# A change to a kernel

A Trainium2 kernel in raw Bass. Each change is traced through the code before it is run; then its result is given, and at the end why.

## The inputs

From the reference program:

~~~python
D_MODEL = 2048
BATCH = 1
SEQ = 1024
DEPTH = 1
CHUNK = 64
D_MIX = D_MODEL
EPS = 1e-6
A_WIDTH = D_MIX // 4
A_GROUPS = 4
A_GDIM = A_WIDTH // A_GROUPS
A_BLOCK = 128
B_HEAD_DIM = 64
B_HEADS = (D_MIX // 2) // B_HEAD_DIM
B_KV_HEADS = 4
B_GQA = B_HEADS // B_KV_HEADS
B_WIDTH = B_HEADS * B_HEAD_DIM
B_KV_WIDTH = B_KV_HEADS * B_HEAD_DIM
WINDOW = 128
WIN_CHUNKS = WINDOW // CHUNK
BAND = WIN_CHUNKS * CHUNK
C_WIDTH = D_MIX - A_WIDTH - B_WIDTH
POOL_SIZES = (2, 4, 8, 16)
C_GROUPS = 4
C_GDIM = C_WIDTH // C_GROUPS
REL_BUCKETS = 32
REL_MAX_DIST = 128
IN_SIZES = (A_WIDTH, A_WIDTH, A_WIDTH,
            B_WIDTH, B_KV_WIDTH, B_KV_WIDTH, B_WIDTH,
            C_WIDTH, C_WIDTH)
D_IN = A_WIDTH * 3 + B_WIDTH * 2 + B_KV_WIDTH * 2 + C_WIDTH * 2
kernel_name = "hybrid_gmlp_swa_pool_streaming_encoder"
_drawn_inputs = setup_inputs
def setup_inputs(seed: int = 0) -> dict:
    key = jax.random.key(seed)
    ks = jax.random.split(key, 13)
    f32 = jnp.float32
    n = lambda k, shape: jax.random.normal(k, shape, dtype=f32)
    return {
        "x": n(ks[0], (BATCH, SEQ, D_MODEL)),
        "norm_g": 1.0 + 0.1 * n(ks[1], (DEPTH, D_MODEL)),
        "w_in": n(ks[2], (DEPTH, D_MODEL, D_IN)) * D_MODEL ** -0.5,
        "a_ln_g": 1.0 + 0.1 * n(ks[3], (DEPTH, A_WIDTH)),
        "a_ln_b": 0.1 * n(ks[4], (DEPTH, A_WIDTH)),
        "a_w_s": n(ks[5], (DEPTH, A_GROUPS, A_BLOCK, A_BLOCK)) * A_BLOCK ** -0.5,
        "a_b_s": 1.0 + 0.1 * n(ks[6], (DEPTH, A_GROUPS, A_BLOCK)),
        "b_sinks": n(ks[7], (DEPTH, B_HEADS)),
        "rel_bias": 0.5 * n(ks[8], (REL_BUCKETS, B_HEADS)),
        "c_w_pool": n(ks[9], (DEPTH, C_GROUPS, C_GDIM, C_GDIM)) * C_GDIM ** -0.5,
        "c_scale": 1.0 + 0.1 * n(ks[10], (DEPTH, C_WIDTH)),
        "w_out": n(ks[11], (DEPTH, D_MIX, D_MODEL)) * D_MIX ** -0.5,
        "final_g": 1.0 + 0.1 * n(ks[12], (D_MODEL,)),
    }
def setup_inputs(seed=0):
    import zlib
    import numpy as np
    out = dict(_drawn_inputs(seed))
    spreads = {}
    factors = {'a_ln_g': 3.791,
     'a_ln_b': 3.707,
     'a_b_s': 2.991,
     'b_sinks': 33.159,
     'rel_bias': 3.246,
     'c_scale': 2.752}
    for name, (base, spread) in spreads.items():
        noise = np.random.default_rng([zlib.crc32(name.encode()), seed]).standard_normal(out[name].shape)
        drawn = base * np.exp(spread * noise) if base else spread * noise
        out[name] = __import__('jax').numpy.asarray(drawn.astype(out[name].dtype))
    for name, factor in factors.items():
        out[name] = (out[name] * factor).astype(out[name].dtype)
    return out
~~~

## The kernel

This version passes the check below. Parts that the changes do not touch are left out, as marked.

~~~python
import math
from contextlib import ExitStack
import numpy as np
import concourse.bass as bass
from concourse import mybir
ALU = mybir.AluOpType
ACT = mybir.ActivationFunctionType
AX = mybir.AxisListType
F32 = mybir.dt.float32
F32R = mybir.dt.float32r
P = 128
SEQ, D = 1024, 2048
# ... lines 13 to 15 left out
KT = D // P
# ... lines 17 to 26 left out
PAIRS = 7
PAIR_F, PAIR_TA, PAIR_TB, PAIR_C, PAIR_A, PAIR_O = range(6)
PRODUCTS = 7
STEPS = 2 * PRODUCTS
CHUNKS = PAIRS * STEPS
TOTAL = CHUNKS
# ... lines 33 to 41 left out
def step(p, g):
    return STEPS * p + g
# ... lines 44 to 60 left out
    for before in range(p):
# ... lines 62 to 64 left out
    return 16 * (n - (1 if BUFS[p][role] == BUFS[0][0] else 0))
ADDS = ({Q_A11: 0, Q_A12: 0, Q_S3: 0, Q_S2: 1, Q_S1: 2, Q_S4: 1, Q_A22: 1},) + tuple(
    {Q_A12: 1 if p >= PAIR_O or not early(p) else 0, Q_A11: 1 if early(p) else 0, Q_S2: 1, Q_S1: 2,
     Q_S4: 1, Q_S3: 2 if early(p) else 1, Q_A22: 1} for p in range(1, PAIRS))
def added(p, q, st):
    n = sum(ST * sum(ADDS[b].values()) for b in range(p))
    for k in ORDERS[p]:
        if k == q:
            return n + ADDS[p][q] * (st + 1)
        n += ST * ADDS[p][k]
def first_copies(p, st):
    return ST * sum(1 for b in range(p) if early(b) and b < PAIR_O) + st + 1
def p1_copies(p, st):
    return ST * sum(1 if early(b) else 2 for b in range(p)) + (1 if early(p) else 2) * (st + 1)
def u_copies(p, st):
    return ST * sum(1 for b in range(p) if early(b)) + st + 1
PIECES = 32
PIECE_AT = tuple(step(PAIR_TA, 8) + m for m in range(16)) + tuple(step(PAIR_TB, 11) + m for m in range(16))
PIECE_OF = {t: m for m, t in enumerate(PIECE_AT)}
def piece(m):
    return m // 16, m // 8 % 2, 4 * (m // 16) + m % 8 // 2, m % 2
POOL_AT = step(PAIR_A, 0)
POOL_UNITS = ((0, 0), (0, 1), (1, 0), (1, 1), (0, 2), (0, 3), (1, 2), (1, 3))
SCALE_A22 = {4: (0, 1, 2, 3), 5: (4, 5, 6, 7)}
SUM_S3 = {3: (0, 1, 2, 3), 4: (4, 5, 6, 7)}
SUM_S2 = {5: (0, 1, 2, 3), 6: (4, 5, 6, 7)}
# ... lines 91 to 107 stand in the diff
    return STEPS + n
M_ORDER = (0, 1, 2, 3, 4, 5, 6, 7, 12, 13, 14, 15, 9, 11, 8, 10)
JOBS = (
    (s2(13), "m", 0, (0,)), (s2(15), "m", 1, (1,)), (s2(17), "m", 2, (0,)), (s2(19), "m", 3, (1,)),
    (s2(23), "s", 0, (0, 1)), (s2(25), "t", 0, (0,)), (s2(27), "s", 1, (0, 1)), (s2(29), "t", 1, (0,)),
    (s2(30), "m", 4, (1,)), (s2(32), "m", 5, (0,)), (s2(34), "m", 6, (1,)), (s2(36), "m", 7, (0,)),
    (s2(39), "s", 2, (0, 1)), (s2(41), "t", 2, (0,)), (s2(44), "s", 3, (0, 1)), (s2(46), "t", 3, (0,)),
    (s2(46), "m", 8, (1,)), (s2(48), "m", 9, (0,)), (s2(48), "m", 10, (1,)), (s2(49), "m", 11, (4,)),
    (s2(50), "s", 4, (0, 5)), (s2(51), "t", 4, (1,)), (s2(53), "m", 12, (2,)), (s2(53), "m", 13, (3,)),
    (s2(54), "s", 5, (0, 5)), (s2(55), "t", 5, (1,)), (s2(55), "m", 14, (4,)), (s2(55), "m", 15, (2,)),
    (s2(56), "s", 6, (3, 5)), (s2(57), "t", 6, (0,)), (s2(57), "s", 7, (1, 4)), (s2(58), "t", 7, (2,)))
STAGES = 6
ITEMS = {"m": 1, "s": 3, "t": 2}
def stage_table():
    stored, table, items, sums = [0] * STAGES, {}, 0, 0
    for t, kind, i, pairs in JOBS:
        before = tuple(stored)
        if kind == "m":
            stored[pairs[0]] += 16
        elif kind == "s":
            stored[pairs[0]] += 16
            stored[pairs[1]] += 4 * 16
        else:
            stored[pairs[0]] += 4 * 16
        table[kind, i] = (before, tuple(stored), items, sums)
        items += ITEMS[kind]
# ... lines 134 to 149 left out
def build(nc, x, x_t, w_b, norm_g, ln_g, ln_b, w_s, b_s, sinks, rel_bias, one_hot, inv_count, w_pool,
# ... lines 151 to 157 left out
    with ExitStack() as ctx:
# ... lines 159 to 162 left out
        def place(name, shape, dt=F32, offset=None):
            size = 4 * int(np.prod(shape[1:]))
            if offset is None:
                offset = at[0]
                at[0] += size
            assert offset % 32 == 0 and offset + size <= base + 4 * arena_floats, name
            return nc.alloc_sbuf_tensor_at(name, shape, dt, offset=offset)
# ... lines 170 to 173 left out
        def sem(name):
            return ctx.enter_context(nc.semaphore(name))
        kb = 2048
        at_op = at[0]
        at[0] += 32 * kb
        at_raw = at[0]
        at[0] += 8 * kb
        w_hi = place("w_hi", [P, 2, GW], F32R)
        w_lo = place("w_lo", [P, 2, GW], F32R)
        at_ring = at[0]
        s_ring = place("s_ring", [P, S_SLOTS, 2, HS], F32R)
        at_x1 = at[0]
        at[0] += 8 * kb
        at_va = at[0]
        at[0] += 4 * kb
        at_ln = at[0]
        ln_g_sb = place("ln_g_sb", [P, 512])
        ln_b_sb = place("ln_b_sb", [P, 512])
        w_s_sb = place("w_s_sb", [P, 4, P])
        b_s_sb = place("b_s_sb", [P, 4, P])
        at_k = at[0]
        k_hi = place("k_hi", [P, CHUNK + SEQ], F32R)
        k_lo = place("k_lo", [P, CHUNK + SEQ], F32R)
        at_v = at[0]
        v = place("v", [P, HALVES * ST, P])
        at_vp = at[0]
        v_prev = place("v_prev", [P, HALVES * ST, P])
        at_bias = at[0]
        bias = place("bias", [P, 8, P])
        at_q = at[0]
        q_hi = place("q_hi", [P, HS], F32R)
        at_probs = at[0]
        probs = place("probs", [P, HIST + HS])
        at_pt = at[0]
        probs_t = place("probs_t", [P, HS])
        rstd_row = [place(f"rstd_row{h}", [P, HS]) for h in range(HALVES)]
        diagonal = [row[:].rearrange("p (t i) -> p t i", t=ST) for row in rstd_row]
        at_stage = at[0]
        stage = place("stage", [P, 4, HS], F32R)
        stage_b = place("stage_b", [P, 4, HS], F32R, offset=at_raw)
        k2_hi = place("k2_hi", [P, HS], F32R, offset=at_probs)
        k2_lo = place("k2_lo", [P, HS], F32R, offset=at_pt)
        v2 = place("v2", [P, ST, P], offset=at_q)
        Wb = [[place(f"w_b{b}{c}", [P, GW], offset=at_op + (16 * c + 4 * b) * kb) for c in range(2)] for b in range(3)]
        def quad(name, offset):
            return place(name, [P, 4, HS], offset=offset)
        at_a = (at_op + 12 * kb, at_op + 28 * kb, at_x1, at_x1 + 4 * kb)
        at_b = (at_raw, at_raw + 4 * kb, at_va, at_ln)
        y11 = [quad("kv11", at_b[0]), quad("ta11", at_a[0]), quad("tb11", at_b[0]), quad("tc11", at_a[3]), quad("tg11", at_b[2]),
               quad("o11", at_a[1]), quad("u11", at_b[0])]
        y12 = [quad("va12", at_b[1]), quad("ta12", at_a[1]), quad("tb12", at_b[1]), quad("tc12", at_a[1]), quad("tg12", at_k),
               quad("o12", at_a[0]), quad("u12", at_b[1])]
        y21 = [quad("kv21", at_b[2]), quad("ta21", at_a[2]), quad("tb21", at_b[2]), quad("tc21", at_a[2]), quad("tg21", at_v),
               quad("o21", at_a[3]), quad("u21", at_b[2])]
        y22 = [quad("va22", at_stage), quad("ta22", at_a[3]), quad("tb22", at_b[3]), quad("tc22", at_a[0]), quad("tg22", at_bias),
               quad("o22", at_a[2]), quad("u22", at_b[3])]
        x_quads = {"a11": [quad(f"xa{h}", at_x1 + 4 * h * kb) for h in range(2)],
                   "a12": [quad(f"xb{h}", at_a[h]) for h in range(2)],
                   "a21": [quad("xc0", at_ln), quad("xc1", at_k + 8 * kb)],
# ... lines 233 to 239 stand in the diff
        stage_c = place("stage_c", [P, 4, HS], F32R, offset=at_b[3])
        stages = (stage[:, 0:2, :], stage[:, 2:4, :], stage_b[:, 0:2, :], stage_b[:, 2:4, :],
                  stage_c[:, 0:2, :], stage_c[:, 2:4, :])
        q_tiles = ((y11[PAIR_TA], y21[PAIR_TA]), (y12[PAIR_TB], y22[PAIR_TB]))
        q_lo = tuple(tuple(place(f"q_lo{b}{h}", [P, 4, HS], F32R, offset=at_q_lo) for h, at_q_lo in enumerate(pair))
                     for b, pair in enumerate(((at_a[0], at_a[2]), (at_b[1], at_b[3]))))
        q_gates = ((y12[PAIR_TA], y22[PAIR_TA]), (y11[PAIR_TB], y21[PAIR_TB]))
        q_from = (((PAIR_TA, Q_A11), (PAIR_TA, Q_A22)), ((PAIR_TB, Q_S4), (PAIR_TB, Q_S1)))
        c_out = (y11[PAIR_C], y21[PAIR_C])
        pool_src = (y12[PAIR_C], y22[PAIR_C])
        a_out = (y12[PAIR_A], y22[PAIR_A])
        pool_x = place("pool_x", [P, HIST + HS], offset=at_raw)
        pool_a = place("pool_a", [P, HIST + HS], offset=at_raw + 4 * 528)
        pool_b = place("pool_b", [P, HIST + HS], offset=at_raw + 8 * 528)
        aux = place("aux", [P, HS], offset=at_q)
        mixed_0 = place("mixed_0", [P, 4, HS], offset=at_a[1])
        mixed_1 = place("mixed_1", [P, 4, HS], offset=at_b[1])
        final_g_sb = place("final_g_sb", [P, D], offset=at_v)
        residual = place("residual", [P, ST, 512], offset=at_stage)
        norm_g_sb = sb("norm_g_sb", [P, KT])
        minus_g_sb = sb("minus_g_sb", [P, KT])
        sink_sb = sb("sink_sb", [P, HEADS])
        rel_sb = sb("rel_sb", [REL_BUCKETS, HEADS])
        one_hot_sb = sb("one_hot_sb", [REL_BUCKETS, REL])
        table_sb = sb("table_sb", [HEADS, REL])
        inv_sb = sb("inv_sb", [P, 4, HIST])
# ... lines 266 to 302 left out
            q, i = FIRST[n // 2], 4 * (n % 2) + k
            return q, i, s_ring[:, i, 0, :], s_ring[:, i, 1, :]
        def sum_tiles(r):
            first, second = ((y11[PAIR_TA], y21[PAIR_TA]), (y12[PAIR_TB], y22[PAIR_TB]), c_out, a_out)[r // 2]
            j = 2 * (r % 2)
            return first[:, j, :], first[:, j + 1, :], second[:, j, :], second[:, j + 1, :]
        def m_tile(n):
            kt = M_ORDER[n]
            return (y11[PAIR_TA], y12[PAIR_TB], a_out[0], c_out[0])[kt // 4][:, kt % 4, :]
        def stage_pairs(kind, i):
            for t, k, n, pairs in JOBS:
                if k == kind and n == i:
                    return tuple(stages[pair] for pair in pairs)
        T = [psum(f"t_bank{i}") for i in range(2)]
        N = [psum(f"n_bank{i}") for i in range(4)]
        e_banks = ctx.enter_context(nc.psum_tensor("e_bank", [P, 2, 512], F32))
        E = [e_banks[:, i, :] for i in range(2)]
        PT_bank, O_bank = T[0], T[1]
        SGU_BANKS = ((E[0], E[1], E[0], E[1]), (T[0], T[1], E[0], E[1]))
        act_warm = sem("act_warm")
        first_loaded = [sem(f"first_loaded{i}") for i in range(8)]
        hi_done, lo_done, group_done = sem("hi_done"), sem("lo_done"), sem("group_done")
        norm_g_loaded = sem("norm_g_loaded")
        a11_loaded = [sem(f"a11_loaded{i}") for i in range(KB)]
        a12_loaded, a21_loaded, a22_loaded = ([sem(f"{a}_loaded{h}") for h in range(2)] for a in ("a12", "a21", "a22"))
        bank_done = [sem(f"bank_done{i}") for i in range(ST)]
        f_hi_done, f_lo_done = sem("f_hi_done"), sem("f_lo_done")
# ... lines 330 to 336 stand in the diff
        table_made = sem("table_made")
        root_done, rstd_done, diagonal_made = sem("root_done"), sem("rstd_done"), sem("diagonal_made")
        rows_made, rows_copied = sem("rows_made"), sem("rows_copied")
        k_scaled, k_turned, v_evac, va_evac = sem("k_scaled"), sem("k_turned"), sem("v_evac"), sem("va_evac")
        k_hi_done, k_lo_done = sem("k_hi_done"), sem("k_lo_done")
        k2_saved, v2_saved, k2_loaded, v2_loaded = sem("k2_saved"), sem("v2_saved"), sem("k2_loaded"), sem("v2_loaded")
        v_ready = sem("v_ready")
        ln_var, ln_root, ln_done = sem("ln_var"), sem("ln_root"), sem("ln_done")
        q_hi_done, q_lo_done = sem("q_hi_done"), sem("q_lo_done")
        s_ready, shifted, exp_done, p_ready = sem("s_ready"), sem("shifted"), sem("exp_done"), sem("p_ready")
        sink_set, scaled = sem("sink_set"), sem("scaled")
        pt_ready, pt_evac, o_ready, o_evac = sem("pt_ready"), sem("pt_evac"), sem("o_ready"), sem("o_evac")
        sgu_ready, mixed_done = sem("sgu_ready"), sem("mixed_done")
        mixed_saved, mixed_loaded = sem("mixed_saved"), [sem(f"mixed_loaded{h}") for h in range(HALVES)]
        sums_made, s_hi_done, s_lo_done = sem("sums_made"), sem("s_hi_done"), sem("s_lo_done")
        stored = [sem(f"stored{i}") for i in range(STAGES)]
        s_loaded = [sem(f"s_loaded{i}") for i in range(S_SLOTS)]
        s_free = sem("s_free")
        w_loaded = [[sem(f"w_loaded{b}{c}") for c in range(2)] for b in range(3)]
        w_summed, y11_summed, y21_summed = sem("w_summed"), sem("y11_summed"), sem("y21_summed")
        first_copied, p1_copied, u_copied = sem("first_copied"), sem("p1_copied"), sem("u_copied")
        y_added = sem("y_added")
        y_scaled_t, y_gated = sem("y_scaled_t"), sem("y_gated")
        pool_in, pool_ready, c_done, a_done = sem("pool_in"), sem("pool_ready"), sem("c_done"), sem("a_done")
        first_res_loaded, res_loaded, res_added = sem("first_res_loaded"), sem("res_loaded"), sem("res_added")
        final_g_loaded = sem("final_g_loaded")
        ssq_done, y_weighed, ssq_summed = sem("ssq_done"), sem("y_weighed"), sem("ssq_summed")
# ... lines 364 to 366 left out
        def w_source(J):
            p, j = divmod(J, STEPS)
            return Wb[BUFS[p][ROLE[p][j // 2]]][j % 2]
        def wait_weights(eng, J, part):
# ... lines 371 to 373 left out
            p, j = divmod(J, STEPS)
# ... lines 375 to 379 left out
        def wait_stored(eng, kind, i, after=True, pairs=range(STAGES)):
            for pair in pairs:
                count = STORED[kind, i][1 if after else 0][pair]
                if count > 0:
                    eng.wait_ge(stored[pair], count)
        def job_pairs(kind, i):
            for t, k, n, pairs in JOBS:
                if k == kind and n == i:
                    return pairs
        block = ctx.enter_context(nc.Block())
        @block.sync
        def _(sp):
            def load_first(n, part):
                sp.dma_start(Wb[BUFS[0][0]][n][:, 512 * part:512 * part + 512],
                             w_b[0, FIRST_BLOCKS[0][0], n, :, 512 * part:512 * part + 512]
                             ).then_inc(first_loaded[4 * n + part], 16)
            def load_a11(r):
                sp.dma_start(a11[r][:], x_t[0, r]).then_inc(a11_loaded[r], 16)
            def load_quad(name, h, done):
                half, k0 = {"a12": (0, KB), "a21": (1, 0), "a22": (1, KB)}[name]
                sp.dma_start(x_quads[name][h][:], x_t[half, k0 + 4 * h:k0 + 4 * h + 4].rearrange("k p s -> p k s")
                             ).then_inc(done[h], 16)
            def save_first(n):
                for k in range(4):
                    q, i, hi, lo = first_slot(n, k)
                    sp.wait_ge(f_lo_done, first_index(n, k))
                    sp.dma_start(x_parts[q, i].rearrange("p h s -> p (h s)"),
                                 s_ring[:, i, :, :].bitcast(F32).rearrange("p h s -> p (h s)")).then_inc(f_saved[i], 16)
# ... lines 408 to 418 stand in the diff
                for dst, src in ((rel_sb[:], rel_bias), (one_hot_sb[:], one_hot), (sink_sb[:], rows(sinks, HEADS)),
                                 (inv_sb[:].rearrange("p g i -> p (g i)"), rows(inv_count, 4 * HIST)),
                                 (w_pool_sb[:].rearrange("p g i -> p (g i)"), w_pool), (c_scale_sb[:], c_scale)):
                    sp.dma_start(dst, src).then_inc(consts_loaded, 16)
            def load_layer_constants():
                sp.wait_ge(rows_squared, 4)
                for dst, src in ((ln_g_sb[:], rows(ln_g, 512)), (ln_b_sb[:], rows(ln_b, 512)),
                                 (w_s_sb[:].rearrange("p g i -> p (g i)"), w_s),
                                 (b_s_sb[:].rearrange("p g i -> p (g i)"), rows(b_s, 512))):
                    sp.dma_start(dst, src).then_inc(ln_loaded, 16)
            def save_table():
                sp.wait_ge(table_copied, 1)
                sp.dma_start(table.rearrange("q h r -> h q r"),
                             table_sb[:].unsqueeze(1).broadcast_to([HEADS, CHUNK, REL])).then_inc(table_stored, 16)
            def save_keys_values(half):
                sp.wait_ge(k_lo_done, 2 * half + 2)
                for part, src in ((0, k2_hi), (1, k2_lo)):
                    sp.dma_start(k_second[part, :, HS * half:HS * half + HS], src[:].bitcast(F32)
                                 ).then_inc(k2_saved, 16)
                sp.wait_ge(v_evac, 2 * ST * (half + 1))
                sp.dma_start(v_second[:, ST * half:ST * half + ST, :], v2[:]).then_inc(v2_saved, 16)
            def save_mixed(half):
                sp.wait_ge(mixed_done, 4 * half + 4)
                sp.dma_start(mixed_dram[half], va[half][:]).then_inc(mixed_saved, 16)
            def save_split(part, slot, lo, done):
                sp.dma_start(part[:, 0, :], slot.bitcast(F32)).then_inc(done, 16)
# ... lines 445 to 474 left out
            def load_s(n):
                p, j = divmod(n, STEPS)
                q = ORDERS[p][j // 2]
                parts = x_parts if p < PAIR_O else m_parts
                if n == STEPS * PAIR_O:
                    wait_stored(sp, "m", 7)
                if n == STEPS * PAIR_O + 1:
                    wait_stored(sp, "m", 13)
                if n == STEPS * PAIR_O + 3:
                    wait_stored(sp, "m", 15)
                if n == STEPS * PAIR_O + 4:
                    wait_stored(sp, "t", 3)
                if n == STEPS * PAIR_O + 5:
                    wait_stored(sp, "t", 7)
                for k in range(4):
                    b = 4 * n + k
                    if k < 3:
                        sp.wait_ge(s_free, 3 * (n - 2) + k + 1)
                    else:
                        sp.wait_ge(group_done, n - 2 + 1)
                    if n < STEPS + 2:
                        sp.wait_ge(f_saved[b % S_SLOTS], 16 * PRODUCTS)
                    sp.dma_start(s_ring[:, b % S_SLOTS, :, :].bitcast(F32).rearrange("p h s -> p (h s)"),
                                 parts[q, 4 * (j % 2) + k].rearrange("p h s -> p (h s)")
                                 ).then_inc(s_loaded[b % S_SLOTS], 16)
            def load_w(buf, p, block_of, c):
                sp.dma_start(Wb[buf][c][:], w_b[p, block_of, c]).then_inc(w_loaded[buf][c], 16)
            def split_done(n):
                sp.wait_ge(lo_done, split_index(n, split_parts(n) - 1) + 1)
            def sums_done(p, count):
                sp.wait_ge(w_summed, 8 * p + count)
            def pair_loads(n):
                p, j = divmod(n, STEPS)
                first, second, third = BUFS[p]
                following = p + 1 < PAIRS
                for c in range(2):
                    if p == PAIR_F:
                        if j == 1 + c:
                            split_done(2 + c)
                            load_w(second, p, B22, c)
                        if j == 8 + c:
                            sums_done(p, 5 + c)
                            load_w(first, p, B22, c)
                            split_done(n)
                            load_w(third, p, B21, c)
                        if j == 10 + c:
                            sums_done(p, 7 + c)
                            load_w(third, p + 1, FIRST_BLOCKS[p + 1][0], c)
# ... lines 523 to 530 stand in the diff
                            split_done(n)
                            load_w(first, p, B22, c)
                        if j == 6 + c:
                            split_done(n)
                            load_w(third, p, B12, c)
                        if j == 9 + c:
                            sums_done(p, 5 + c)
                            load_w(first, p, B21, c)
                        if following and j == 10 + c:
                            split_done(n)
                            load_w(third, p + 1, FIRST_BLOCKS[p + 1][0], c)
                        if following and j == 11 + c:
                            sums_done(p, 7 + c)
                            load_w(first, p + 1, FIRST_BLOCKS[p + 1][1], c)
                        if following and j == 12 + c:
                            split_done(n)
                            load_w(second, p + 1, FIRST_BLOCKS[p + 1][2], c)
                    else:
                        if j == 8 + c:
                            split_done(n)
                            load_w(third, p, B21, c)
                        if following and j == 6 + c:
                            split_done(n)
                            load_w(second, p + 1, FIRST_BLOCKS[p + 1][0], c)
                        if following and j == 11 + c:
                            sums_done(p, 7 + c)
                            load_w(third, p + 1, FIRST_BLOCKS[p + 1][1], c)
                        if following and j == 12 + c:
                            split_done(n)
# ... lines 560 to 581 left out
            def result_loads(n):
                p, j = divmod(n, STEPS)
                if n == STEPS * PAIR_A + 5:
# ... lines 585 to 589 left out
                if n == STEPS * PAIR_A + 7:
# ... lines 591 to 594 left out
                if n == STEPS * PAIR_A + 13:
                    sp.wait_ge(a_done, 1)
                    sp.dma_start(y11[PAIR_O][:], x_rows(0, 0)).then_inc(first_res_loaded, 16)
                if n == STEPS * PAIR_O + 2:
                    sp.wait_ge(a_done, 2)
                    sp.dma_start(final_g_sb[:], rows(final_g, D)).then_inc(final_g_loaded, 16)
                if n == STEPS * PAIR_O + 8:
                    sp.dma_start(y11[PAIR_O + 1][:], x_rows(0, 2)).then_inc(first_res_loaded, 16)
                if p >= PAIR_O:
                    i = 3 * (p - PAIR_O)
                    for k, (at_step, m, c) in enumerate(((6, 0, 1), (9, 1, 1), (12, 1, 0))):
                        if j == at_step:
                            if i + k > 0:
                                sp.wait_ge(res_added, i + k)
                            sp.dma_start(residual[:], x_rows(m, 2 * (p - PAIR_O) + c)).then_inc(res_loaded, 16)
            load_first(0, 0)
            sp.dma_start(norm_g_sb[:], norm_g).then_inc(norm_g_loaded, 16)
            load_a11(0)
            for r in range(1, KB):
                load_first(r // 4, r % 4)
                load_a11(r)
            second, third = BUFS[0][1:]
            load_w(second, 0, FIRST_BLOCKS[0][1], 0)
            load_quad("a12", 0, a12_loaded)
            save_first(0)
            load_w(second, 0, FIRST_BLOCKS[0][1], 1)
            load_quad("a12", 1, a12_loaded)
            for n in range(CHUNKS):
                J = n
                save_jobs(J)
                if n < STEPS - 1:
                    save_first(n + 1)
# ... lines 627 to 634 stand in the diff
                    load_quad("a21", 1, a21_loaded)
                    load_quad("a22", 0, a22_loaded)
                if n == 2:
                    load_quad("a22", 1, a22_loaded)
                if n == 5:
                    load_constants()
                if n == AT_TABLE + 2:
                    save_table()
                if n == 14:
                    load_layer_constants()
# ... lines 645 to 651 stand in the diff
                        save_keys_values(half)
                    if n == AT_SGU[half][1] + 2:
                        save_mixed(half)
                if J == PIECE_AT[15] + 1:
# ... lines 656 to 663 stand in the diff
                                              (2, y11[PAIR_O + 1], y_normed, 4), (3, y12[PAIR_O + 1], y_normed, 8)):
                        sp.wait_ge(done, count)
                        sp.dma_start(out[0:HS, 512 * c:512 * c + 512].rearrange("(t r) d -> r t d", t=ST), y[:]
                                     ).then_inc(y_stored, 16)
            for st in range(ST):
                s0 = HS + P * st
                for c, y, done, count in ((3, y22[PAIR_O + 1], y_normed, 8 + 2 * st + 1),
                                          (0, y21[PAIR_O], y_scaled, 8 + 2 * st + 1),
                                          (2, y21[PAIR_O + 1], y_normed, 8 + 2 * st + 2),
                                          (1, y22[PAIR_O], y_scaled, 8 + 2 * st + 2)):
                    sp.wait_ge(done, count)
                    sp.dma_start(out[s0:s0 + P, 512 * c:512 * c + 512], y[:, st, :]).then_inc(y_stored, 16)
            sp.wait_ge(y_stored, 16 * (4 + 4 * ST))
        @block.gpsimd
        def _(pool):
            settled = [0]
            def settle(ins):
                settled[0] += 1
                ins.then_inc(pool_settled, 1)
                pool.wait_ge(pool_settled, settled[0])
            pool.memset(ones[:], 1.0).then_inc(consts_set, 1)
            pool.memset(eps_sb[:], EPS).then_inc(consts_set, 1)
            settle(pool.memset(ident[:], 0.0))
            pool.affine_select(out=ident[:], in_=ident[:], compare_op=ALU.not_equal, fill=1.0, base=0,
                               pattern=[[-1, P]], channel_multiplier=1).then_inc(consts_set, 1)
            pool.wait_ge(consts_loaded, 16 * 6)
# ... lines 690 to 697 left out
        def _(sc):
# ... lines 699 to 704 left out
            def square_piece(p, q):
                y, m, c = {Q_A11: (y11, 0, 0), Q_S4: (y12, 0, 1), Q_S3: (y22, 1, 1), Q_A22: (y21, 1, 0)}[q]
                k = {Q_S4: 1, Q_S3: 2, Q_A22: 3}.get(q)
# ... lines 708 to 712 left out
            def finish_first():
                sc.wait_ge(ssq_summed, 1)
                sc.activation(root_y[0][:], ssq_sum[0][:], ACT.Sqrt, bias=eps_sb[:], scale=1.0 / D
# ... lines 716 to 726 left out
            def second_root(st, n, count):
                sc.wait_ge(ssq_summed, count)
                sc.activation(root_y[1][:, st:st + n], ssq_sum[1][:, st:st + n], ACT.Sqrt, bias=eps_sb[:], scale=1.0 / D
# ... lines 730 to 743 left out
                q, i, hi, lo = first_slot(n, k)
                src, scale = first_source(q, i)
                if q == Q_A12:
                    sc.wait_ge(a12_loaded[i // 4], 16)
                elif q == Q_A11:
                    sc.wait_ge(a11_loaded[i], 16)
                elif q == Q_S2:
                    sc.wait_ge(s2_made, i + 1)
                elif q == Q_S1:
                    sc.wait_ge(s1_made, i + 1)
                elif q == Q_S4:
                    sc.wait_ge(s4_made, i + 1)
                elif q == Q_S3:
                    sc.wait_ge(s3_made, i + 1)
                else:
                    sc.wait_ge(a22_scaled, i + 1)
                if n >= 2:
                    if k < 3:
                        sc.wait_ge(s_free, 3 * (n - 2) + k + 1)
                    else:
                        sc.wait_ge(group_done, n - 2 + 1)
                    sc.wait_ge(f_saved[i], 16 * (n // 2))
                if scale is None:
                    sc.activation(hi, src[:], ACT.Copy).then_inc(f_hi_done, 1)
                else:
                    sc.activation(hi, src[:], ACT.Copy, scale=scale).then_inc(f_hi_done, 1)
            def scale_a22(r):
# ... lines 771 to 777 stand in the diff
                sc.wait_ge(consts_set, 3)
                sc.wait_ge(rows_squared, ST * (half + 1))
                sc.activation(root_row[:, half, :], ssq_x[:, ST * half:ST * half + ST], ACT.Sqrt, bias=eps_sb[:],
                              scale=1.0 / D).then_inc(root_done, 1)
            def copy_rows(half):
                sc.wait_ge(rows_made, half + 1)
                sc.activation(rstd_row[half][:], E[1], ACT.Copy).then_inc(rows_copied, 1)
            def keys_values(half):
                sc.wait_ge(rstd_done, half + 1)
                sc.wait_ge(f_lo_done, 4 * STEPS)
                if half == 1:
                    sc.wait_ge(v2_saved, 16)
                for st in range(ST):
                    if half == 0:
                        sc.wait_ge(y11_summed, st + 1)
                    else:
                        sc.wait_ge(y_added, added(PAIR_F, Q_A22, st))
                    scale, y = rstd_col[:, half, st:st + 1], kv[half][:, st, :]
                    sc.activation(y[:, 0:2 * P], y[:, 0:2 * P], ACT.Copy, scale=scale).then_inc(k_scaled, 1)
                    sc.activation(v[:, ST * half + st, :], y[:, 2 * P:3 * P], ACT.Copy, scale=scale).then_inc(v_evac, 1)
                    sc.activation(v2[:, st, :], y[:, 3 * P:4 * P], ACT.Copy, scale=scale).then_inc(v_evac, 1)
            def keys_hi(half):
                for pair, dst in ((0, k_hi[:, CHUNK + HS * half:CHUNK + HS * half + HS]), (1, k2_hi[:])):
                    sc.wait_ge(k_turned, 2 * half + pair + 1)
                    if pair == 1 and half == 1:
                        sc.wait_ge(k2_saved, 32)
                    sc.activation(dst, T[pair][:], ACT.Copy).then_inc(k_hi_done, 1)
# ... lines 805 to 856 left out
            def copy_first(p, sts):
                if p == PAIR_TA:
                    sc.wait_ge(f_lo_done, 4 * STEPS)
# ... lines 860 to 882 left out
            def copy_u(p, sts):
                if p == PAIR_TA:
                    sc.wait_ge(rows_squared, ROW_TILES)
# ... lines 886 to 894 left out
            def copies_of(J, before):
                pp, jj = divmod(J - 1 if before else J, STEPS)
# ... lines 897 to 941 left out
            for J in range(TOTAL):
                p, j = divmod(J, STEPS)
                if 0 < J < 2 * STEPS:
# ... lines 945 to 951 left out
                for r in SCALE_A22.get(J, ()):
                    scale_a22(r)
                if 0 < J < STEPS - 1:
                    for k in range(4):
                        first_hi(J + 1, k)
                for t in ROWS_SQUARED.get(J, ()):
# ... lines 958 to 961 left out
                for half in range(HALVES):
                    if J == AT_ROOT[half]:
                        row_roots(half)
                    if J == AT_TURN[half] + 1:
                        keys_hi(half)
                    if J == AT_ROWS[half] + 1:
                        copy_rows(half)
                    if J == AT_KV[half]:
                        keys_values(half)
                    if J == AT_GELU[half]:
                        va_out(half)
                    if J == AT_STATS[half]:
# ... lines 974 to 980 left out
                was_p, was_j = divmod(J - 1, STEPS)
                if J >= 2 * STEPS:
# ... lines 983 to 1011 left out
        def _(ve):
# ... lines 1013 to 1124 left out
            def weight_sums(n):
                p, j = divmod(n, STEPS)
# ... lines 1127 to 1161 left out
            def first_of_y22(p):
                if p == PAIR_TA:
                    ve.wait_ge(rows_squared, ROW_TILES)
# ... lines 1165 to 1298 left out
            def softmax_scores(m):
# ... lines 1300 to 1308 left out
                for c in range(2):
                    rows = slice(64 * c, 64 * c + 64)
                    for tl in range(2):
                        at, t = 256 * tl + 64 * c, 2 * tp + tl
                        last = ve.scalar_tensor_tensor(
                            out=logits[rows, 2 * tl:2 * tl + 2, 0:P], in0=e_banks[rows, :, at:at + P],
                            scalar=score_scale[rows, half, t:t + 1], in1=bias[rows, 2 * (i % 4):2 * (i % 4) + 2, :],
# ... lines 1316 to 1370 left out
            for n in range(CHUNKS):
                J = n
                p, j = divmod(n, STEPS)
# ... lines 1374 to 1380 left out
                if 0 < n < STEPS - 1:
                    if n <= 8:
                        weight_sums(n)
                    for r in SUM_S3.get(n, ()):
                        sum_s3(r)
                    for r in SUM_S2.get(n, ()):
                        sum_s2(r)
                    for r in SUM_S1.get(n, ()):
                        sum_s1(r)
                    for r in SUM_S4.get(n, ()):
                        sum_s4(r)
                    split_lo(J + 1)
                    for k in range(4):
                        first_lo(n + 1, k)
                if n == 5:
                    for st in range(ST):
                        sum_y11(st)
                if n == 8:
                    for st in range(ST):
                        sum_y21(st)
                if J - 1 in PIECE_OF:
                    softmax_scores(PIECE_OF[J - 1])
                if STEPS <= J + 1 < TOTAL:
                    split_lo(J + 1)
                if J in PIECE_OF and PIECE_OF[J] % 2 == 0:
                    query_lo(PIECE_OF[J])
                for k, gate in enumerate(GATES):
                    if J == gate[0]:
                        scale_rows(k)
                if J - 3 in PIECE_OF:
                    values_out(PIECE_OF[J - 3])
                if J - 1 in PIECE_OF:
# ... lines 1413 to 1419 stand in the diff
                    settle(ve.memset(w_s_sb[64:128, :, 0:64], 0.0))
                for half in range(HALVES):
                    if J == AT_ROOT[half]:
                        row_norms(half)
                    if J == AT_TURN[half] + 1:
                        keys_lo(half)
                    if J == AT_STATS[half]:
                        layer_stats(half)
                    if J == AT_NORM[half][0]:
                        layer_roots(half)
                        layer_norm(half, 0)
                        layer_norm(half, 1)
                    if J == AT_NORM[half][1]:
                        layer_norm(half, 2)
                        layer_norm(half, 3)
                    for k in range(2):
                        if J == AT_SGU[half][k] + 1:
                            mixed(half, 2 * k)
                            mixed(half, 2 * k + 1)
                if J == AT_ROWS[1] + 1:
                    previous_values()
                u = J - POOL_AT
                if 0 <= u < 8:
                    pool_gate(u)
                if 0 <= u + 1 < 8:
                    pool_half(u + 1)
# ... lines 1446 to 1485 left out
        def _(pe):
# ... lines 1487 to 1525 left out
            def operand_ready(n, k):
                b = 4 * n + k
                if n < STEPS:
# ... lines 1529 to 1548 left out
            def pair_step(n):
                J = n
                p, c = n // STEPS, n % 2
# ... lines 1552 to 1578 left out
            def last_product():
                n0 = CHUNKS - 2
# ... lines 1581 to 1599 left out
            def scores(m):
# ... lines 1601 to 1610 left out
                for tl in range(2):
                    at = P * (2 * tp + tl)
                    q0 = HS * half + at
                    for k, (q_part, k_part) in enumerate(((q_hi, k_hi), (q_hi, k_lo), (tile_lo, k_hi))):
                        for a in range(2):
                            rows = slice(64 * a, 64 * a + 64)
                            mm = pe.matmul(E[a][:, 256 * tl:256 * tl + WINDOW], q_part[rows, at:at + P],
                                           k_part[rows, q0:q0 + WINDOW], start=k == 0, stop=k == 2)
# ... lines 1619 to 1669 left out
            for J in range(TOTAL):
# ... lines 1671 to 1685 left out
                for half in range(HALVES):
                    for k in range(2):
                        if J == AT_SGU[half][k]:
                            sgu(half, 2 * k)
                            sgu(half, 2 * k + 1)
                    if J == AT_ROWS[half]:
                        row_factors(half)
                    if J == AT_TURN[half]:
# ... lines 1694 to 1715 left out
def kernel(x, norm_g, w_in, a_ln_g, a_ln_b, a_w_s, a_b_s, b_sinks, rel_bias, c_w_pool, c_scale, w_out, final_g):
# ... lines 1717 to 1724 left out
    arrays = {
# ... lines 1726 to 1738 left out
        "final_g": final_g.reshape(1, D),
# ... lines 1740 to 1744 left out
    out = nc.dram_tensor("out_dram", (SEQ, D), F32, kind="ExternalOutput").ap()
    build(nc, *args, out)
    r = run_bass_kernel_spmd(nc, [arrays], core_ids=[0])
    return r.results[0]["out_dram"].reshape(1, SEQ, D)
~~~

## The check

Each version is built for the chip and then run in the instruction-level simulator with its race detector on. The run must end, and the outputs must be finite and agree with the reference within bounds. A version can fail by a data race, a semaphore race, a deadlock, NaN or inf, wrong values, a read of memory that it has not written, or a refusal by the build. The simulator fills memory that was never written with NaN and refuses most reads of bytes that still belong to an earlier tile. The race detector takes semaphore waits and drains, with what follows from them, as order. Queue order serves between TensorE's matmuls and transposes, except in the row-tile case below; on another engine it does not order a compute instruction's write after an earlier compute instruction's read, whatever the distance. It also counts as data races, when nothing orders them, two engines on one PSUM bank and 32-partition quadrant, reads included; two matmuls from different row tiles of one tiling mode into one bank and quadrant; and two Pool instructions in which different Q7 cores both read or both write the same 16 partitions, the cores being counted from each operand's start partition. A wait on an engine's compute instruction covers its earlier compute instructions. Most reads of SBUF or PSUM bytes last written under another tensor's name are refused, padding included.

## Change 1, to the kernel above

~~~diff
--- before.py
+++ after.py
@@ -91,17 +91,17 @@
 SUM_S1 = {7: (0, 1, 2, 3), 8: (4, 5, 6, 7)}
 SUM_S4 = {9: (0, 1, 2, 3), 10: (4, 5, 6, 7)}
 ROW_TILES = HALVES * ST
-ROWS_LOADED = {9: (0, 1), 11: (2, 3), 13: (4, 5), 15: (6, 7)}
-ROWS_SQUARED = {10: (0, 1), 12: (2, 3), 14: (4, 5), 16: (6, 7)}
-AT_ROOT = (12, 16)
-AT_ROWS = (13, 19)
-AT_KV = (14, 17)
-AT_TURN = (15, 18)
+ROWS_LOADED = {10: (0, 1), 11: (2, 3), 13: (4, 5), 15: (6, 7)}
+ROWS_SQUARED = {12: (0, 1), 13: (2, 3), 15: (4, 5), 17: (6, 7)}
+AT_ROOT = (13, 17)
+AT_ROWS = (14, 20)
+AT_KV = (14, 18)
+AT_TURN = (15, 19)
 AT_TABLE = 8
-AT_GELU = (13, 17)
-AT_STATS = (14, 18)
-AT_NORM = ((15, 16), (19, 19))
-AT_SGU = ((17, 18), (19, 20))
+AT_GELU = (14, 18)
+AT_STATS = (15, 19)
+AT_NORM = ((16, 17), (19, 20))
+AT_SGU = ((18, 19), (20, 21))
 K_1 = (0, 2, 4, 6, 12, 14, 8, 10)
 K_2 = (1, 3, 5, 7, 13, 15, 9, 11)
 def s2(n):
@@ -233,7 +233,7 @@
                    "a22": [quad(f"xd{h}", at_k + 4 * h * kb) for h in range(2)]}
         a11, a12, a21, a22 = ([x_quads[name][r // 4][:, r % 4, :] for r in range(KB)]
                               for name in ("a11", "a12", "a21", "a22"))
-        row_tile = [place(f"rows{t}", [P, D], offset=((at_ln, at_k + 8 * kb), (at_x1, at_x1 + 4 * kb))[t // 4][t % 2])
+        row_tile = [place(f"rows{t}", [P, D], offset=((at_ln, at_k + 8 * kb), (at_x1, at_x1 + 4 * kb))[min(t // 2, 1)][t % 2])
                     for t in range(ROW_TILES)]
         kv = (y11[PAIR_F], y21[PAIR_F])
         va = (y12[PAIR_F], y22[PAIR_F])
@@ -330,7 +330,7 @@
         f_saved = [sem(f"f_saved{i}") for i in range(S_SLOTS)]
         a22_scaled, s3_made, s2_made, s1_made, s4_made = (sem("a22_scaled"), sem("s3_made"), sem("s2_made"),
                                                           sem("s1_made"), sem("s4_made"))
-        rows_loaded, rows_squared = [sem(f"rows_loaded{i}") for i in range(2)], sem("rows_squared")
+        rows_loaded, rows_squared = [sem(f"rows_loaded{i}") for i in range(4)], sem("rows_squared")
         ln_loaded = sem("ln_loaded")
         consts_loaded, consts_set = sem("consts_loaded"), sem("consts_set")
         table_copied, table_stored, bias_loaded = sem("table_copied"), sem("table_stored"), sem("bias_loaded")
@@ -408,11 +408,11 @@
             def load_rows(t):
                 if t == 0:
                     sp.wait_ge(f_lo_done, 40)
-                if t == 4:
+                if t == 2:
                     sp.wait_ge(s4_made, KB)
-                if t >= 2:
+                if t >= 4:
                     sp.wait_ge(rows_squared, t - 1)
-                sp.dma_start(row_tile[t][:], x[P * t:P * t + P, :]).then_inc(rows_loaded[t % 2], 16)
+                sp.dma_start(row_tile[t][:], x[P * t:P * t + P, :]).then_inc(rows_loaded[t if t < 4 else 2 + t % 2], 16)
             def rows(a, n):
                 return bass.AP(a.tensor, 0, [[0, P], [1, n]])
             def load_constants():
@@ -523,8 +523,8 @@
                         if j == 11 + c:
                             split_done(10 + c)
                             load_w(first, p + 1, FIRST_BLOCKS[p + 1][1], c)
-                        if j == 12 + c:
-                            split_done(n)
+                        if j == 13:
+                            split_done(12 + c)
                             load_w(second, p + 1, FIRST_BLOCKS[p + 1][2], c)
                     elif early(p):
                         if j == c:
@@ -627,8 +627,6 @@
                 if n == 0:
                     load_w(third, 0, FIRST_BLOCKS[0][2], 0)
                     load_quad("a21", 0, a21_loaded)
-                if STEPS <= n + 2 < STEPS + 2:
-                    load_s(n + 2)
                 pair_loads(n)
                 if n == 1:
                     load_w(third, 0, FIRST_BLOCKS[0][2], 1)
@@ -645,7 +643,7 @@
                 if n == 16:
                     sp.wait_ge(table_stored, 16)
                     load_bias(0)
-                for t in ROWS_LOADED.get(n, ()):
+                for t in ROWS_LOADED.get(n, ()) if n < STEPS - 1 else ():
                     load_rows(t)
                 for half in range(HALVES):
                     if n == AT_TURN[half] + 2:
@@ -656,8 +654,10 @@
                     second_keys()
                 if J == PIECE_AT[15] + 3:
                     second_values()
-                if STEPS + 2 <= n + 2 < CHUNKS:
+                if STEPS <= n + 2 < CHUNKS:
                     load_s(n + 2)
+                for t in ROWS_LOADED.get(n, ()) if n >= STEPS - 1 else ():
+                    load_rows(t)
                 result_loads(n)
                 if n == CHUNKS - 2:
                     for c, y, done, count in ((0, y11[PAIR_O], y_scaled, 4), (1, y12[PAIR_O], y_scaled, 8),
@@ -771,7 +771,7 @@
                 sc.wait_ge(a22_loaded[r // 4], 16)
                 sc.activation(a22[r][:], a22[r][:], ACT.Copy, scale=gain(Q_A22, r)).then_inc(a22_scaled, 1)
             def square_rows(t):
-                sc.wait_ge(rows_loaded[t % 2], 16 * (t // 2 + 1))
+                sc.wait_ge(rows_loaded[t if t < 4 else 2 + t % 2], 16 * max(t // 2, 1))
                 sc.activation(row_tile[t][:], row_tile[t][:], ACT.Square, accum_out=ssq_x[:, t:t + 1]
                               ).then_inc(rows_squared, 1)
             def row_roots(half):
@@ -1413,7 +1413,7 @@
                     softmax_norm(PIECE_OF[J - 1])
                 if n > 8:
                     weight_sums(n)
-                if J == 15:
+                if J == 16:
                     ve.wait_ge(ln_loaded, 16 * 4)
                     ve.memset(k_hi[:, 0:CHUNK].bitcast(F32), 0.0)
                     ve.memset(k_lo[:, 0:CHUNK].bitcast(F32), 0.0)
~~~

### Trace

1. The hunks, in order.
   - Schedule tables: row loads at steps 10/11/13/15, squares at 12/13/15/17, and shifts for roots, rows, KV, turn, GELU, stats, norm and SGU.
   - `row_tile`: tiles 0,1 at `at_ln`, `at_k + 8 * kb`; tiles 2..7 alternate on `at_x1`, `at_x1 + 4 * kb`.
   - `rows_loaded`: four semaphores instead of two.
   - `load_rows`: the `s4_made` wait moves to t == 2, and `rows_squared` waits start at t = 4.
   - `pair_loads`: both halves of TA's third block load at step 13.
   - SP loop: `load_s(14)` and `load_s(15)` move after `pair_loads`, and row loads from step 13 on follow `load_s`.
   - `square_rows`: new index and count. ve constants: J 15 becomes 16.

2. Addresses. `kb` is 2048 bytes, so a row tile is 8192 bytes, or 4 kb. `min(t // 2, 1)` gives 0,0,1,1,1,1,1,1, and `t % 2` picks the side. Both x1 slots lie inside the 8 kb reserved there. No space is added.

3. Does x1 still hold live data when tile 2 arrives at SP step 11? It belonged to `xa0`, `xa1`. The last sums, `SUM_S4`, run at ve steps 9 and 10, and `sp.wait_ge(s4_made, KB)` covers them. Splits that might still read x1 are covered as well. In the same SP step `save_first(12)` comes first and waits `f_lo_done` at `first_index(12, k)`, beyond the splits of groups 10 and 11. `first_source` is left out, but a source made at step 10 for group 11 is inside that wait. Tile 3 follows on the same queue after the same waits.

4. Tiles 0,1 at SP step 10 wait `f_lo_done` 40, as before, one step later. `save_first(11)` comes ahead and is stronger. No new exposure here.

5. Reuse of x1. t=4 waits `rows_squared` 3 (tile 2 squared), t=5 waits 4 (tile 3), t=6 waits 5 (tile 4), t=7 waits 6 (tile 5). Each count names exactly the tile on the same side, because Act squares in order and every square increments. Each tile is written by its own DMA under its own name before being read.

6. Semaphore counts. t=0..3 use indices 0..3 and wait 16·max(t//2,1) = 16. t=4: index 2, wait 32; t=6: index 2, wait 48; t=5 and t=7: index 3, waits 32 and 48. The Trainium skill's page on DMA warns that two DMAs in flight sharing one semaphore can satisfy a wait early. Tile 4 is issued only after tile 2's square, which itself waited for 16, so index 2 never has two in flight. The same holds for index 3.

7. Users of the regions of tiles 0 and 1. `load_layer_constants` at step 14 waits `rows_squared` 4, covering tile 0. `load_bias(0)` at 16 comes later on the same SP. `v2` at `at_q` overlaps tile 1: `at_k + 16384` to 24576 includes q_hi at `at_k + 20992`. Act writes `v2` at J=14, after squaring tile 1 at 12. Queue order is not enough, but `row_roots(0)` at J=13 executes `sc.wait_ge(rows_squared, 4)`, so the square has completed.

8. Roots. Act J=13 squares 2,3 and then enters `row_roots(0)` waiting 4; J=17 squares 6,7 and then waits 8. Squares stand before the half loop, so neither waits on itself. `copy_u` and `first_of_y22` wait for all eight at TA. Could one stand on Act ahead of the squares at J=17? TA products end at odd steps 15, 17, 19, so a "before" copy at J=17 would concern step 16, no product end. Their exact calls are left out; nothing printed puts one there.

9. SP order and deadlock. At n=12, `pair_loads` waits `split_done(11)`; `load_s(14)` then waits s_free 37..39 and group_done 13, so PE step 12, which needs operands already loaded. Slots 0..3 had their seventh save at SP step 11. At n=13, `j == 13` runs c=0 with `split_done(12)` and c=1 with `split_done(13)`; the latter comes from ve step 12. `load_s(15)` waits group 13. Then t=4 waits for Act J=13, whose tiles were loaded at n=11. At n=15, t=6 and t=7 wait on Act J=15, whose tiles were loaded at n=13. No cycle appears.
   TA's third block is needed for its third product around step 18; loads keep their order on each `w_loaded`. The body of `weight_sums` is left out.

10. ve J=16: the `ln_loaded` wait and the memsets precede the half loop, so `layer_norm(0, 0)` at 16 sees the constants. The masked `w_s_sb` is ready before PE's sgu at 18.

11. `AT_STATS[1]` and `AT_NORM[1][0]` are both 19. ve runs `layer_stats(1)` before `layer_roots(1)`, and Act's root is at its own J=19. Half 0's `mixed(0, 0)` and `mixed(0, 1)` come before half 1 in the loop, so PE's second sgu at 19 is not blocked behind the norm. Norms at 19 and 20 precede sgu at 20 and 21.

12. PSUM. The half-1 turn at 19 uses T, with key copies at 20 and sgu(1, 0..1) in T at 20: the old spacing. Rows at 20 use E[1], copied at 21; sgu(1, 2..3) in E at 21: also the old spacing. New is that `mixed(1, 2)` and `mixed(1, 3)` run on ve at J=22, the step of piece 0 (`step(PAIR_TA, 8)` = 22), whose `scores` write E[0] and E[1]. `query_lo(0)` on ve now precedes those mixed calls instead of following them, so a wait on `q_lo_done` alone would no longer cover the E reads. Whether `scores` waits `mixed_done` lies in the left-out lines 1601 to 1610. An explicit wait there would form no cycle, since ve reaches mixed without needing scores(0).

13. `save_mixed(1)` moves to SP step 23, before the first stage job at 27. `save_keys_values(1)` at 21 stays before piece 0; the Act-side waits for it are left out.

14. Weighing: every printed line closes. The riskiest new access is the load of tile 2 over x1 at step 11, closed by `sp.wait_ge(s4_made, KB)` together with `save_first`. The remaining doubt is the E banks at step 22, whose deciding lines are not printed. The forecast is a pass, with a PSUM data race as the likeliest alternative.

Verdict before the run: it passes the check (chance of passing: 73 in 100).

### Result

The version passed the check. It also gave the right result on a Trainium2 chip.

## Why change 1 passed

A near version failed with a semaphore race:

~~~text
SemaphoreRace: Activation (I-1805) waits for semaphore $146 rows_loaded0 >= 16, which can be met by SP (I-283) (incremented it to 16) and also by SP (I-298) (incremented it to 32): on hardware the wait may pass after either.
~~~

From that version to this one:

~~~diff
--- before.py
+++ after.py
@@ -331,5 +331,5 @@
         a22_scaled, s3_made, s2_made, s1_made, s4_made = (sem("a22_scaled"), sem("s3_made"), sem("s2_made"),
                                                           sem("s1_made"), sem("s4_made"))
-        rows_loaded, rows_squared = [sem(f"rows_loaded{i}") for i in range(2)], sem("rows_squared")
+        rows_loaded, rows_squared = [sem(f"rows_loaded{i}") for i in range(4)], sem("rows_squared")
         ln_loaded = sem("ln_loaded")
         consts_loaded, consts_set = sem("consts_loaded"), sem("consts_set")
@@ -413,5 +413,5 @@
                 if t >= 4:
                     sp.wait_ge(rows_squared, t - 1)
-                sp.dma_start(row_tile[t][:], x[P * t:P * t + P, :]).then_inc(rows_loaded[t % 2], 16)
+                sp.dma_start(row_tile[t][:], x[P * t:P * t + P, :]).then_inc(rows_loaded[t if t < 4 else 2 + t % 2], 16)
             def rows(a, n):
                 return bass.AP(a.tensor, 0, [[0, P], [1, n]])
@@ -772,5 +772,5 @@
                 sc.activation(a22[r][:], a22[r][:], ACT.Copy, scale=gain(Q_A22, r)).then_inc(a22_scaled, 1)
             def square_rows(t):
-                sc.wait_ge(rows_loaded[t % 2], 16 * (t // 2 + 1))
+                sc.wait_ge(rows_loaded[t if t < 4 else 2 + t % 2], 16 * max(t // 2, 1))
                 sc.activation(row_tile[t][:], row_tile[t][:], ACT.Square, accum_out=ssq_x[:, t:t + 1]
                               ).then_inc(rows_squared, 1)
~~~

The change puts tiles 2 and 3 in `at_x1`, `at_x1 + 4 * kb`, so their loads at SP step 11 need no square of tiles 0 and 1; the old `if t >= 2` wait is now `if t >= 4`. Act squares tile 0 only at J=12, so the loads of tiles 0 and 2 can be in flight together.

In the near version both incremented `rows_loaded[t % 2]`, and the message says that the Act wait `rows_loaded0 >= 16` can be met by SP I-283 or by I-298. Those are likely tiles 0 and 2; the message names no tile. The passing kernel before the change shared the semaphore safely, because tile 2 waited `rows_squared` 1.

Here tiles 0 to 3 use indices 0 to 3, each waited at 16. Tiles 4 and 6 add to index 2, 5 and 7 to index 3, waited at 32 and 48. Each later load waits `rows_squared, t - 1`: tile 4 waits 3, tile 6 waits 5, so the previous increment has been consumed.

The rule comes from the message and from the Trainium skill's page on DMA, which states that two DMAs in flight on one semaphore can satisfy a wait early. The x1 bytes themselves are freed by `sp.wait_ge(s4_made, KB)` and the preceding `save_first(12)`.

The trace in hindsight. The forecast was right. Steps 5 and 6 decided it: they recount the `rows_squared` thresholds and show that indices 2 and 3 never have two loads in flight. Step 6 does not spell out that tiles 0 and 2 now overlap in flight, which is what the extra semaphores are for.

The pass settles, for the checker, the open doubt of step 12 on the E banks at step 22, which rested on the left-out body of `scores`. It also settles step 8 on the `copy_u` and `first_of_y22` calls, step 3 on `first_source`, and steps 9 and 13 on `weight_sums` and Act-side waits. The chip gave the right result, which alone proves no ordering.

To carry over. When a buffer move lets DMA loads drop the wait that kept them one at a time, check every completion semaphore they share: each load whose increment a wait does not count needs its own semaphore, or must be ordered after that wait or after the increments that the wait counted.
